# A change to a kernel

A Trainium2 kernel in Tile for eight cores. Each change is traced through the code before it is run; then its result is given, and at the end why.

## The inputs

From the reference program:

~~~python
D_MODEL = 1024
BATCH = 1
SEQ = 256
DEPTH = 2
GRID_W = 64
CTX_LEN = 256
N_MIXERS = 2
RET_HEADS = 4
RET_QK_DIM = D_MODEL // RET_HEADS
RET_V_DIM = 2 * D_MODEL // RET_HEADS
RET_CHUNK = 128
NAT_HEAD_DIM = 32
NAT_HEADS = D_MODEL // NAT_HEAD_DIM
NAT_WIN_ROWS = 8
NAT_WIN_COLS = 16
MLP_HIDDEN = 4 * D_MODEL
ROPE_BASE = 10000.0
LN_EPS = 1e-5
DN_ALPHA = (2.0 * DEPTH) ** 0.25
DN_BETA = (8.0 * DEPTH) ** -0.25
N_RET_LAYERS = (DEPTH + 1) // 2
N_NAT_LAYERS = DEPTH // 2
kernel_name = 'hybrid_retention_natten_dit'
_drawn_inputs = setup_float32
def setup_float32(seed: int = 0) -> dict:
    key = jax.random.key(0)
    ks = jax.random.split(key, 17)
    f32 = jnp.float32
    def nrm(k, shape, scale):
        return jax.random.normal(k, shape, f32) * scale
    qk_w = RET_HEADS * RET_QK_DIM
    v_w = RET_HEADS * RET_V_DIM
    base_decay = jnp.log(-jnp.log(1.0 - 2.0 ** (-5.0 - jnp.arange(RET_HEADS, dtype=f32))))
    return {
        'x': nrm(ks[0], (BATCH, SEQ, D_MODEL), 1.0),
        'c': nrm(ks[1], (BATCH, D_MODEL), 1.0),
        'ctx': nrm(ks[2], (BATCH, CTX_LEN, D_MODEL), 1.0),
        'c_ctx': nrm(ks[3], (D_MODEL,), 1.0),
        'ada_w': nrm(ks[4], (DEPTH, D_MODEL, 6 * D_MODEL), 0.5 * D_MODEL ** -0.5),
        'ada_b': nrm(ks[5], (DEPTH, 6 * D_MODEL), 0.02),
        'ret_w_in': nrm(ks[6], (N_RET_LAYERS, D_MODEL, 2 * qk_w + 2 * v_w), D_MODEL ** -0.5),
        'ret_w_o': nrm(ks[7], (N_RET_LAYERS, v_w, D_MODEL), DN_BETA * v_w ** -0.5),
        'ret_decay': base_decay + nrm(ks[8], (N_RET_LAYERS, 2, RET_HEADS), 0.1),
        'nat_w_in': nrm(ks[9], (N_NAT_LAYERS, D_MODEL, 3 * D_MODEL), D_MODEL ** -0.5),
        'nat_w_o': nrm(ks[10], (N_NAT_LAYERS, D_MODEL, D_MODEL), DN_BETA * D_MODEL ** -0.5),
        'nat_rpb': nrm(ks[11], (N_NAT_LAYERS, NAT_HEADS, 2 * NAT_WIN_ROWS - 1, 2 * NAT_WIN_COLS - 1), 0.1),
        'mlp_w1': nrm(ks[12], (DEPTH, D_MODEL, MLP_HIDDEN), D_MODEL ** -0.5),
        'mlp_w2': nrm(ks[13], (DEPTH, MLP_HIDDEN, D_MODEL), DN_BETA * MLP_HIDDEN ** -0.5),
        'ln_g': 1.0 + nrm(ks[14], (DEPTH, 2, D_MODEL), 0.02),
        'ln_b': nrm(ks[15], (DEPTH, 2, D_MODEL), 0.02),
    }
def setup_float32(seed=0):
    import zlib
    import numpy as np
    out = dict(_drawn_inputs(seed))
    spreads = {}
    factors = {'ada_b': 3.274, 'nat_rpb': 64.0}
    for name, (base, spread) in spreads.items():
        noise = np.random.default_rng([zlib.crc32(name.encode()), seed]).standard_normal(out[name].shape)
        drawn = base * np.exp(spread * noise) if base else spread * noise
        out[name] = jnp.asarray(drawn.astype(out[name].dtype))
    for name, factor in factors.items():
        out[name] = (out[name] * factor).astype(out[name].dtype)
    return out
def setup_inputs():
    return {k: jnp.asarray(v).astype(jnp.bfloat16) for k, v in setup_float32(0).items()}
~~~

## The kernel

This version passes the check below. Parts that the changes do not touch are left out, as marked.

~~~python
import numpy as np
import ml_dtypes
from concourse import mybir, bass
from concourse.libnrt import PhysicalAddress
BF = mybir.dt.bfloat16
F32 = mybir.dt.float32
ALU = mybir.AluOpType
ACT = mybir.ActivationFunctionType
AX = mybir.AxisListType
GROUPS = [list(range(8))]
ALPHA = (2.0 * 2) ** 0.25
EPS = 1e-5
# ... lines 13 to 23 left out
def _bf_consts():
    ident = np.eye(128, dtype=np.float32)
    se = np.zeros((128, 240), np.float32)
    sc = np.zeros((128, 176), np.float32)
# ... lines 28 to 30 left out
    flip = np.zeros((128, 128), np.float32)
    p_ = np.arange(128)
# ... lines 33 to 35 left out
    cs = np.clip(qc - 8, 0, 48)
    kc = np.arange(64)
    ok = (kc[None, :] >= cs[:, None]) & (kc[None, :] < cs[:, None] + 16)
    neg = np.where(ok, 0.0, -1e30)
    a_hi = float(np.float32(ALPHA).astype(ml_dtypes.bfloat16))
    out = [ident, se, sc, flip, neg, a_hi * ident, (ALPHA - a_hi) * ident]
    return np.concatenate(out, 1).astype(ml_dtypes.bfloat16)
def _f32_consts():
    p = np.arange(128)
# ... lines 45 to 51 stand in the diff
    r = (t // 64).astype(np.float32)[:, None] * inv
    c = (t % 64).astype(np.float32)[:, None] * inv
    half = (t >= 128).astype(np.float32)[:, None]
    return np.concatenate([np.cos(r), np.cos(c), np.sin(r), np.sin(c), half], 1).astype(np.float32)
def kernel(tc, ins, outs):
    import contextlib
    nc = tc.nc
    pid = nc.sync.partition_id()
# ... lines 60 to 66 left out
    pad_dram = nc.dram_tensor("rpb_pad", (64, 128), BF)
    with contextlib.ExitStack() as es:
        cst = es.enter_context(tc.sbuf_pool(name="cst", bufs=1))
        wts = es.enter_context(tc.sbuf_pool(name="wts", bufs=1))
        act = es.enter_context(tc.sbuf_pool(name="act", bufs=1))
        tmp = es.enter_context(tc.sbuf_pool(name="tmp", bufs=2))
# ... lines 73 to 75 left out
        def bank(shape, dt=F32, nm="bank"):
            return psp.tile(shape, dt, name=nm, tag="bank")
# ... lines 78 to 80 left out
        V, S_, P_, T_ = nc.vector, nc.scalar, nc.gpsimd, nc.tensor
        wz = cst.tile([128, 512], BF, name="wz")
        V.memset(wz[:], 0.0)
        wbank = wps.tile([128, 512], F32, name="wbank")
        def warm(n, cols=512):
            for _ in range(n):
                T_.matmul(wbank[:, 0:cols], lhsT=wz[:, 0:128], rhs=wz[:, 0:cols], start=True, stop=True)
        epsc = cst.tile([128, 1], F32, name="epsc")
        V.memset(epsc[:], EPS)
        pad = cst.tile([64, 128], BF, name="pad")
        V.memset(pad[:], 0.0)
        cvec = cst.tile([128, 2, 8], BF, name="cvec")
        S_.dma_start(out=cvec[:, 0], in_=ins["c"][0].rearrange("(p k) -> p k", p=128))
        S_.dma_start(out=cvec[:, 1], in_=ins["c_ctx"][:].rearrange("(p k) -> p k", p=128))
# ... lines 95 to 98 left out
        ab0a = cst.tile([128, 2], BF, name="ab0a")
        S_.dma_start(out=ab0a[:], in_=ins["ada_b"][0][bass.ds(pid_a * 256, 256)].rearrange("(b p) -> p b", p=128))
        cid = cst.tile([128, 128], BF, name="cid")
        S_.dma_start(out=cid[:], in_=bfc[:, 0:128])
        ident = cid[:]
        cb = cst.tile([128, 992], BF, name="cb")
# ... lines 105 to 110 left out
        wqk = wts.tile([128, 8, 2, 256], BF, name="wqk", tag="wqk")
        def load_wk(i):
            return nc.sync.dma_start(out=wqk[:, 4 * i:4 * i + 4, 1], in_=win[:, 4 * i:4 * i + 4, bass.ds(hh * 256 + 1024, 256)])
        load_wk(0)
        th = cst.tile([128, 2, 8], F32, name="th")
        S_.activation(th[:], cvec[:], ACT.Exp, scale=-1.0)
        V.tensor_scalar(out=th[:], in0=th[:], scalar1=1.0, scalar2=None, op0=ALU.add)
# ... lines 118 to 124 stand in the diff
        def ada_mm(w, nb):
            ps = bank([128, nb, 2], nm="ps_ada")
            for b in range(nb):
                for k in range(8):
                    T_.matmul(ps[:, b], lhsT=w[:, k, 128 * b:128 * b + 128], rhs=scv[:, k], start=(k == 0), stop=(k == 7))
            return ps
        def ada_send(ps, ab, nb, nm, st):
            mine = cst.tile([128, 2, nb], F32, name=f"mm{nm}")
            ev = V.tensor_tensor(out=mine[:], in0=ps[:].rearrange("p b v -> p v b"), in1=ab.unsqueeze(1).broadcast_to([128, 2, nb]), op=ALU.add)
            full = cst.tile([128, 2, 8, nb], F32, name=f"mf{nm}")
            with tc.collective(replica_groups=GROUPS, shared_outs=[full[:]], sems=1, stream=st) as cc:
                (r,) = cc.sems
                i = cc.remote_dma_broadcast_einops(full[:], mine[:], remote_sem=r, repeat="R p v b -> S p v R b")
                cc.wait_inc(r, i, acquire=[full[:]])
            return full[:].rearrange("p v r b -> p v (r b)"), ev
        warm(11)
        ps = ada_mm(aw0a, 2)
# ... lines 142 to 148 left out
        ij = cst.tile([64, 12, 2, 4, 16], BF, name="ij")
        for j in range(2):
            P_.tensor_copy(ij[:, :, j], ident[0:64, 0:48].rearrange("p (g c) -> p g c", c=4).unsqueeze(3).broadcast_to([64, 12, 4, 16]))
# ... lines 152 to 155 left out
        rope = cst.tile([128, 257], F32, name="rope")
        nc.sync.dma_start(out=rope[:], in_=ropec[bass.ds(jj * 128, 128), :])
        nc.sync.dma_start(out=fc[:, 0:132], in_=f32c[:, 0:132])
# ... lines 159 to 164 left out
        ab0b = cst.tile([128, 4], BF, name="ab0b")
        xT = act.tile([128, 2, 8, 128], BF, name="xT", tag="t4a")
        hT0 = act.tile([128, 2, 8, 128], BF, name="hT0", tag="t4b")
        for s in range(2):
            pt = bank([128, 8, 128], BF, nm="ps_xT")
            for k in range(8):
                T_.transpose(pt[:, k], xown[:, s, 128 * k:128 * k + 128], ident)
            if s == 0:
                V.tensor_copy(xT[:, s], pt[:])
            else:
                S_.copy(xT[:, s], pt[:])
            warm(2)
        nc.sync.dma_start(out=aw0b[:], in_=adw[0][:, :, bass.ds(pid * 512 + 2048, 512)])
        S_.dma_start(out=ab0b[:], in_=ins["ada_b"][0][bass.ds(pid_a * 512 + 2048, 512)].rearrange("(b p) -> p b", p=128))
        warm(4)
        op1 = cst.tile([128, 2, 8], F32, name="op1")
        V.tensor_scalar(out=op1[:], in0=mod0[:, :, 8:16], scalar1=1.0, scalar2=None, op0=ALU.add)
        for s in range(2):
            for k in range(8):
                if k not in (1, 4, 7):
                    V.tensor_scalar(out=hT0[:, s, k], in0=xT[:, s, k], scalar1=op1[:, s, k:k + 1], scalar2=mod0[:, s, k:k + 1], op0=ALU.mult, op1=ALU.add)
                else:
                    S_.activation(hT0[:, s, k], xT[:, s, k], ACT.Identity, scale=op1[:, s, k:k + 1], bias=mod0[:, s, k:k + 1])
        lam = cst.tile([128, 2], F32, name="lam")
        S_.activation(lam[:], dec[:], ACT.Exp)
        P_.tensor_scalar(out=lam[:], in0=lam[:], scalar1=-1.0, scalar2=None, op0=ALU.mult)
        lf, lb = lam[:, 0:1], lam[:, 1:2]
        sm = cst.tile([128, 12], F32, name="sm")
        P_.tensor_tensor(out=sm[:, 0:1], in0=lf, in1=J, op=ALU.mult)
        P_.tensor_scalar(out=sm[:, 1:2], in0=J, scalar1=-1.0, scalar2=1.0, op0=ALU.mult, op1=ALU.add)
        P_.tensor_tensor(out=sm[:, 1:2], in0=sm[:, 1:2], in1=lb, op=ALU.mult)
        P_.tensor_tensor(out=sm[:, 2:3], in0=sm[:, 0:1], in1=sm[:, 1:2], op=ALU.subtract)
        P_.tensor_tensor(out=sm[:, 3:4], in0=sm[:, 0:1], in1=sm[:, 1:2], op=ALU.add)
        P_.tensor_scalar(out=sm[:, 3:4], in0=sm[:, 3:4], scalar1=128.0, scalar2=None, op0=ALU.mult)
        P_.tensor_scalar(out=sm[:, 4:6], in0=lam[:], scalar1=256.0, scalar2=None, op0=ALU.mult)
        P_.tensor_scalar(out=sm[:, 6:7], in0=J, scalar1=256.0, scalar2=128.0, op0=ALU.mult, op1=ALU.add)
        P_.tensor_scalar(out=sm[:, 7:8], in0=J, scalar1=-256.0, scalar2=384.0, op0=ALU.mult, op1=ALU.add)
        P_.tensor_tensor(out=sm[:, 6:8], in0=sm[:, 6:8], in1=lam[:], op=ALU.mult)
        P_.tensor_scalar(out=sm[:, 8:9], in0=lb, scalar1=-1.0, scalar2=None, op0=ALU.mult)
# ... lines 204 to 208 left out
        P_.tensor_scalar(out=dpos, in0=diff, scalar1=0.0, scalar2=None, op0=ALU.max)
        P_.tensor_scalar(out=dneg, in0=diff, scalar1=0.0, scalar2=None, op0=ALU.min)
        def masks_act():
            S_.activation(e[0], dpos, ACT.Exp, scale=lf)
            S_.activation(e[1], dneg, ACT.Exp, scale=nlb)
            S_.activation(e[2], diff, ACT.Exp, scale=lf, bias=sm[:, 4:5])
            S_.activation(e[3], diff, ACT.Exp, scale=nlb, bias=sm[:, 5:6])
            S_.activation(e[4], diff, ACT.Exp, scale=lf, bias=sm[:, 6:7])
            S_.activation(e[5], diff, ACT.Exp, scale=nlb, bias=sm[:, 7:8])
            S_.activation(msk[:, 1, 0], diff, ACT.Exp, scale=sm[:, 2:3], bias=sm[:, 3:4])
        def masks_pool():
            P_.affine_select(out=e[0], in_=e[0], pattern=[[1, 128]], compare_op=ALU.is_ge, fill=0.0, base=0, channel_multiplier=-1)
            P_.affine_select(out=e[1], in_=e[1], pattern=[[-1, 128]], compare_op=ALU.is_ge, fill=0.0, base=0, channel_multiplier=1)
            P_.tensor_tensor(out=msk[:, 0, 0], in0=e[0], in1=e[1], op=ALU.add)
            P_.tensor_tensor(out=msk[:, 0, 1], in0=e[2], in1=e[3], op=ALU.add)
            P_.tensor_tensor(out=msk[:, 1, 1], in0=e[4], in1=e[5], op=ALU.add)
# ... lines 225 to 229 left out
        def proj(s, w, n=512, mid=None):
            ps = bank([128, n], nm="ps_proj")
            for k in range(8):
                if mid is not None and k in mid:
                    mid[k]()
                T_.matmul(ps[:], lhsT=hT0[:, s, k], rhs=w[:, k], start=(k == 0), stop=(k == 7))
# ... lines 236 to 238 left out
        def rope_lat(ps, i):
# ... lines 240 to 243 left out
            first = V.tensor_tensor(out=ra, in0=pv, in1=cosT, op=ALU.mult)
            V.tensor_tensor(out=rb, in0=pv, in1=sinT, op=ALU.mult)
            V.tensor_tensor(out=ov[:, :, 0], in0=ra[:, :, 0], in1=rb[:, :, 1], op=ALU.subtract)
            V.tensor_tensor(out=ov[:, :, 1], in0=ra[:, :, 1], in1=rb[:, :, 0], op=ALU.add)
            return first
        def qk_tr(i, s):
            pt = bank([128, 2, 128], BF, nm="ps_qkT")
            for d in range(2):
                T_.transpose(pt[:, d], qkb[:, s, i, 128 * d:128 * d + 128], ident)
            V.tensor_copy((kT if i else qT)[:, :, s], pt[:])
        psk = proj(0, wqk[:, :, 1], 256)
        ps = proj(1, wqk[:, :, 1], 256)
        S_.activation(qkb[:, 1, 1], ps[:], ACT.Copy)
        psq = proj(0, wqk[:, :, 0], 256)
        ps = proj(1, wqk[:, :, 0], 256)
        S_.copy(qkb[:, 1, 0], ps[:])
        rope_lat(psk, 1)
        rope_lat(psq, 0)
        ps = proj(0, wv[:])
        S_.copy(vv[:, 0], ps[:])
# ... lines 264 to 266 left out
        ps = proj(1, wv[:])
# ... lines 268 to 278 left out
        def silu_gate(ps):
            tg = tmp.tile([128, 512], F32, name="tg")
            S_.activation(tg[:], ps[:], ACT.Exp, scale=-1.0)
            S_.activation(tg[:], tg[:], ACT.Ln, bias=1.0)
            S_.activation(tg[:], tg[:], ACT.Exp, scale=-1.0)
            return tg, ps
        def silu_mul(s, t):
            V.tensor_tensor(out=sg[:, s], in0=t[0][:], in1=t[1][:], op=ALU.mult)
        g0 = silu_gate(proj(0, wg[:]))
        pada = ada_mm(aw0b, 4)
        mod0b, ev0b = ada_send(pada, ab0b[:], 4, "0b", 0)
        after(nc.sync.dma_start(out=cb[:, 128:992], in_=bfc[:, 128:992]), evkv)
        nc.sync.dma_start(out=fc[:, 132:388], in_=f32c[:, 132:388])
        xr = act.tile([128, 2, 256], BF, name="xr")
        for s in range(2):
            for j in range(2):
                v = ins[("x", "ctx")[s]][0][bass.ds(pid * 16 + 128 * j, 16), :]
# ... lines 296 to 301 stand in the diff
            for t_, nm in ((lng, "ln_g"), (lnb, "ln_b")):
                v = ins[nm].rearrange("a b (c f) -> c (a b) f", c=4)
                P_.dma_start(out=t_[0:64, n], in_=v[:, n].unsqueeze(1).broadcast_to([4, 16, 256]))
        for t_ in (lng, lnb):
            P_.dma_start(out=t_[64:128], in_=t_[0:64])
        w1, w2 = [], []
        def load_w1(l, dep=None):
            w = wts.tile([128, 8, 512], BF, name=f"w1_{l}", tag=("w10", "wqk")[l])
            d = nc.sync.dma_start(out=w[:], in_=ins["mlp_w1"][l].rearrange("(k p) n -> p k n", p=128))
            if dep is not None:
                after(d, dep)
            w1.append(w)
        def load_w2(l, dep=None):
            w = wts.tile([128, 4, 1024], BF, name=f"w2_{l}", tag=("w20", "wv")[l])
            d = nc.sync.dma_start(out=w[:], in_=ins["mlp_w2"][l].rearrange("(e p) n -> p e n", p=128))
            if dep is not None:
                after(d, dep)
            w2.append(w)
# ... lines 320 to 322 left out
        ab1 = cst.tile([128, 6], BF, name="ab1")
# ... lines 324 to 327 left out
        def mod_rows(l, parts, gates):
            mb = cst.tile([128, 64], BF, name=f"modbf{l}")
# ... lines 330 to 334 left out
        def mod_rows2(l, mb):
            pt = bank([64, 128], BF, nm="ps_modT")
            T_.transpose(pt[:], mb[:], ident)
            rows = cst.tile([64, 128], BF, name=f"modrows{l}")
            V.tensor_copy(rows[:], pt[:])
            return rows
        def row_pair(rows, x):
            ps = bank([128, 2, 2, 128], nm="ps_rows")
            for n in range(2):
                for u in range(2):
                    T_.matmul(ps[:, n, u], lhsT=ij[:, 2 * (x + n) + u].rearrange("p j c t -> p (j c t)"), rhs=rows[:], start=True, stop=True)
            return ps[:].rearrange("p n u f -> p n (u f)")
        def gate_mm(rows, r):
            pss = []
            for n in range(2):
                ps = bank([128, 4, 128], nm="ps_gate")
                for i in range(4):
                    T_.matmul(ps[:, i], lhsT=ident[0:64, r + 4 * n + i:r + 4 * n + i + 1].broadcast_to([64, 128]), rhs=rows[:], start=True, stop=True)
                pss.append(ps)
            return pss
        def gate_cp(pss, nm, tag=None):
            t_ = cst.tile([128, 1024], BF, name=nm, tag=tag or nm)
            for n in range(2):
                S_.copy(t_[:, 512 * n:512 * n + 512], pss[n][:].rearrange("p i f -> p (i f)"))
            return t_
        def gate_row(rows, r, nm, tag=None):
            return gate_cp(gate_mm(rows, r), nm, tag)
        def sel_e(c, j):
            o = 128 + 112 - (64 * j + 16 * c)
            return cb[:, o:o + 128]
        def sel_c(c):
            o = 368 + 48 - 16 * c
            return cb[:, o:o + 128]
        class Block:
# ... lines 369 to 371 left out
                self.dsts, self.n = dsts, 0
            def send(self, src, out=None, **kw):
                dst, sem = self.dsts[self.n], self.cc.sems[self.n]
                self.n += 1
                i = self.cc.remote_dma_broadcast_einops(dst[:] if out is None else out(dst), src, remote_sem=sem, **kw)
                self.cc.wait_inc(sem, i, acquire=[dst[:]])
                if self.n == len(self.dsts):
# ... lines 379 to 389 stand in the diff
            S_.activation(out, var, ACT.Ln, bias=epsc[:])
            S_.activation(out, out, ACT.Exp, scale=-0.5)
        S = act.tile([128, 2, 3, 128], BF, name="S")
        def scores(o, kt):
            ps = bank([128, 3, 128], nm="ps_s")
            for d in range(2):
                T_.matmul(ps[:, 0], lhsT=kt[:, d, 0], rhs=qT[:, d, 0], start=(d == 0), stop=(d == 1))
            for d in range(2):
                T_.matmul(ps[:, 1:3].rearrange("p a b -> p (a b)"), lhsT=kt[:, d, 1], rhs=qT[:, d].rearrange("p a b -> p (a b)"), start=(d == 0), stop=(d == 1))
            V.scalar_tensor_tensor(out=S[:, o, 0:2], in0=ps[:, 0:2], scalar=1.0 / 16.0, in1=msk[:, o], op0=ALU.mult, op1=ALU.mult)
            V.scalar_tensor_tensor(out=S[:, o, 2], in0=ps[:, 2], scalar=1.0 / 16.0, in1=msk[:, o, 0], op0=ALU.mult, op1=ALU.mult)
        scores(0, kT)
        scores(1, kTp)
        m0v = mod0b.rearrange("p v (n i) -> p v n i", n=4)
        xb = Block(1, rc_tile("c0", "rcB0"), *hT_tile("c0", "hTc0"), rc_tile("c1", "rcB1"), *hT_tile("c1", "hTc1"))
        mb0 = mod_rows(0, [(0, mod0b[:, 0, 8:24]), (16, mod0b[:, 1, 8:24])], (32, m0v[:, :, 0::3]))
        class LN:
            def __init__(self, nm, ax, ti, bf=False):
# ... lines 408 to 441 stand in the diff
                    f = slice(128 * u, 128 * u + 128)
                    V.scalar_tensor_tensor(out=self.hb[:, f], in0=self.t_[:, f], scalar=self.tot[:, 3:4], in1=B[:, f], op0=ALU.mult, op1=ALU.add)
# ... lines 444 to 450 stand in the diff
            def tr(self):
                self.pt = [bank([128, 128], BF, nm="ps_hT") for u in range(2)]
                for u in range(2):
                    T_.transpose(self.pt[u][:], self.hb[:, 128 * u:128 * u + 128], ident)
            def send(self, block):
                hT = []
                for u in range(2):
                    hs = act.tile([128, 128], BF, name=f"hs{self.nm}{u}")
                    self.ev = V.tensor_copy(hs[:], self.pt[u][:])
                    hT.append(block.gather(hs[:]))
                return hT
        onT, rst, on, omv = [], [], [], []
        def o_stats(s):
            st = act.tile([128, 6], F32, name=f"ost{s}")
            V.bn_stats(out=st[:], in_=po[s][:])
            mv = act.tile([128, 2], F32, name=f"omv{s}")
            V.bn_aggr(out=mv[:], in_=st[:])
            omv.append(mv)
            r_ = act.tile([128, 1], F32, name=f"orstd{s}")
            rstd_chain(r_[:], mv[:, 1:2])
            rst.append(r_)
        def on_mul(s):
            o_ = act.tile([128, 512], BF, name=f"on{s}", tag=f"PT{2 + s}")
            V.scalar_tensor_tensor(out=o_[:], in0=po[s][:], scalar=omv[s][:, 0:1], in1=sg[:, s], op0=ALU.subtract, op1=ALU.mult)
            on.append(o_)
        def on_tr(s):
            pt = bank([128, 4, 128], BF, nm="ps_onT")
            for e4 in range(4):
                T_.transpose(pt[:, e4], on[s][:, 128 * e4:128 * e4 + 128], ident)
            o_ = act.tile([128, 4, 128], BF, name=f"onT{s}", tag=f"PT{s}")
            S_.copy(o_[:], pt[:])
            onT.append(o_)
        def ab(nm, pair, li):
            a_ = cst.tile([128, 256], F32, name=f"A{nm}")
            b_ = cst.tile([128, 256], F32, name=f"B{nm}")
            V.scalar_tensor_tensor(out=a_[:], in0=pair[:, 1], scalar=1.0, in1=lng[:, li], op0=ALU.add, op1=ALU.mult)
            V.scalar_tensor_tensor(out=b_[:], in0=pair[:, 1], scalar=1.0, in1=lnb[:, li], op0=ALU.add, op1=ALU.mult)
            V.tensor_tensor(out=b_[:], in0=b_[:], in1=pair[:, 0], op=ALU.add)
            return a_, b_
        po = []
        def o_mm(s):
            ps = bank([128, 512], nm="ps_o")
# ... lines 493 to 496 left out
            for n, (o, b, v_) in enumerate(seq):
                T_.matmul(ps[:], lhsT=S[:, o, b], rhs=v_, start=(n == 0), stop=(n == len(seq) - 1))
            po.append(ps)
        silu_mul(0, g0)
        gt1, rws = [], []
        def head0():
            o_mm(0)
            o_stats(0)
        psg = proj(1, wg[:], 512, {4: head0, 6: lambda: rws.append(mod_rows2(0, mb0))})
        rows0 = rws[0]
# ... lines 507 to 517 stand in the diff
                if mid is not None and e4 == 2:
                    mid()
# ... lines 520 to 526 stand in the diff
        silu_mul(1, g1)
# ... lines 528 to 539 stand in the diff
        gmm = gate_mm(rows0, 48)
        lc[0].s2()
        lc[0].s3()
        gt1.append(gate_cp(gmm, "g1_1"))
        lc[0].n1(AB0[0][0][:])
        lc[0].n2(AB0[0][1][:])
        psy0 = y_mm(1, 0)
        lc[0].tr()
        hT1[0] = lc[0].send(xb)
# ... lines 549 to 551 left out
        rcs.append(xb.a2a(ys[1][:]))
        load_w2(0, evy1)
        load_aw1(3, 8)
        ax1[0] = lc[0].resid(0)
        AB0.append(ab("01", row_pair(rows0, 2), 0))
        gt2 = [gate_row(rows0, 40, "g2_0")]
        lc[1].begin()
# ... lines 559 to 562 left out
        def mlp1(l, hT, uT, m, mid=None):
            ps = bank([128, 2, 8, 16], nm="ps_u")
            for kk in range(8):
                if mid is not None and kk == 4:
                    mid()
                T_.matmul(ps[:], lhsT=w1[l][:, fblk(kk), 128 * m:128 * m + 128], rhs=rhs_k(hT, kk), start=(kk == 0), stop=(kk == 7))
            return square_relu(ps, uT, m)
        def square_relu(ps, uT, m):
            p_ = ps[:].rearrange("p j r t -> p (j r t)")
            ru = tmp.tile([128, 256], F32, name="ru")
            S_.activation(ru[:], p_, ACT.Relu)
            return V.tensor_tensor(out=uT[:, m].rearrange("p j r t -> p (j r t)"), in0=ru[:], in1=ru[:], op=ALU.mult)
        def mlp1_halves(l, hT, uT, mids):
            ps = [bank([128, 2, 8, 16], nm="ps_u") for m in range(4)]
            for u in range(2):
                for m in range(4):
                    if (u, m) in mids:
                        mids[u, m]()
                    for kk in range(4 * u, 4 * u + 4):
                        T_.matmul(ps[m][:], lhsT=w1[l][:, fblk(kk), 128 * m:128 * m + 128], rhs=rhs_k(hT, kk), start=(kk == 0), stop=(kk == 7))
                    if u == 1:
                        square_relu(ps[m], uT, m)
        def mlp2_mm(l, uT, j, mid=None):
            ps = [bank([128, 512], nm="ps_y2") for n in range(2)]
            for n, ms in ((0, (0, 1, 2)), (1, (0, 1, 2)), (0, (3,)), (1, (3,))) if j == 0 else ((0, (0, 1, 2, 3)), (1, (0, 1, 2, 3))):
                if mid is not None and ms == (3,) and n == 0:
                    mid()
                for m in ms:
                    T_.matmul(ps[n][:], lhsT=uT[:, m, j].rearrange("p r t -> p (r t)"), rhs=w2[l][:, m, 512 * n:512 * n + 512], start=(m == 0), stop=(m == 3))
# ... lines 592 to 609 stand in the diff
            lc[1].s3()
            lc[1].n1(AB0[1][0][:])
            lc[1].n2(AB0[1][1][:])
        mlp1_halves(0, hT1[0], uT[0], {(1, 0): lambda: gt2.append(gate_row(rows0, 56, "g2_1")), (1, 2): lc1a})
        lc1()
        nwin = ins["nat_w_in"][0].rearrange("(k p) n -> p k n", p=128)
        nw = wts.tile([128, 3, 8, 128], BF, name="nw", tag="wg")
        nwo = wts.tile([128, 1024], BF, name="nwo", tag="wo")
        def load_nw(i, dep=None):
            d = nc.sync.dma_start(out=nw[:, i], in_=nwin[:, :, bass.ds(pid * 128 + 1024 * i, 128)])
            if dep is not None:
                after(d, dep)
        rcm = [[None] * 2, [None] * 2]
        ps0 = mlp2_mm(0, uT[0], 0)
        mlp2_ev(ps0, ysm[0], 0, gt2[0])
        pada = ada_mm(aw1, 6)
        lc[1].tr()
        hT1[1] = lc[1].send(xb)
        mf1 = cst.tile([128, 2, 8, 6], F32, name="mf1")
        xb = Block(0, rc_tile("m00", "rcA0"), mf1, rc_tile("m01", "rcA1"))
        rcm[0][0] = xb.a2a(ysm[0][:, 0])
        mm1 = cst.tile([128, 2, 6], F32, name="mm1")
        V.tensor_tensor(out=mm1[:], in0=pada[:].rearrange("p b v -> p v b"), in1=ab1[:].unsqueeze(1).broadcast_to([128, 2, 6]), op=ALU.add)
        xb.send(mm1[:], repeat="R p v b -> S p v R b")
        ax1[1] = lc[1].resid(0)
        mod1 = mf1[:].rearrange("p v r b -> p v (r b)")
        ev01 = mlp2(0, uT[0], ysm[0], 1, gt2[0])
        rcm[0][1] = xb.a2a(ysm[0][:, 1])
        biasr = act.tile([128, 2, 4, 4, 64], BF, name="biasr", tag="t4e")
        for r in range(4):
            src = bass.AP(pad_dram, r * 16 * 128, [[1, 64], [128, 16], [1, 64]])
            d = nc.sync.dma_start(out=biasr[64 * (r % 2): 64 * (r % 2) + 64, r // 2].rearrange("p h i k -> p (h i) k"), in_=src)
            if r == 0:
                after(d, ev01)
        def bias_mask(j):
            b = biasr[:, j].rearrange("p h i k -> p (h i) k")
            P_.tensor_tensor(out=b, in0=b, in1=neg, op=ALU.add)
        le = [LN("e0", ax1[0], 0), LN("e1", ax1[1], 1)]
        hT2 = [None] * 2
# ... lines 649 to 654 stand in the diff
        nc.sync.dma_start(out=nwo[:], in_=ins["nat_w_o"][0])
        mlp1(0, hT1[1], uT[1], 1)
        m2 = []
        mlp1(0, hT1[1], uT[1], 2, lambda: m2.append(mod_rows2(1, mb1)))
        rows1 = m2[0]
# ... lines 660 to 666 stand in the diff
            le[0].s3()
            le[0].n1(AB1[0][0][:])
            le[0].n2(AB1[0][1][:])
        mlp1(0, hT1[1], uT[1], 3)
        bias_mask(0)
        le0()
        xb = Block(1, *hT_tile("e0", "hTe0"), rc_tile("m10", "rcB0"), rc_tile("m11", "rcB1"))
        pse = mlp2_mm(0, uT[1], 0)
        le[0].tr()
        hT2[0] = le[0].send(xb)
        mlp2_ev(pse, ysm[1], 0, gt2[1])
        rcm[1][0] = xb.a2a(ysm[1][:, 0])
        mlp2(0, uT[1], ysm[1], 1, gt2[1])
        rcm[1][1] = xb.a2a(ysm[1][:, 1])
        xe = Block(2, *hT_tile("e1", "hTe1"))
        g1n = gate_row(rows1, 48, "g1n", "g1_0")
        AB1.append(ab("11", row_pair(rows1, 2), 1))
        bias_mask(1)
        ax2 = le[0].resid(1)
        kN = act.tile([128, 2, 256], BF, name="kN")
        vN = act.tile([128, 4, 4, 33], BF, name="vN")
        P_.memset(vN[:, :, :, 32:33], 1.0)
        qz = act.tile([128, 4, 256], BF, name="qz", tag="qz")
        def nat_proj(i, s):
            ps = bank([128, 2, 8, 16], nm="ps_nat")
            for kk in range(8):
                T_.matmul(ps[:], lhsT=nw[:, i, fblk(kk)], rhs=rhs_k(hT2[s], kk), start=(kk == 0), stop=(kk == 7))
            return ps[:].rearrange("p j r t -> p (j r t)")
        def nat_v(s, ps=None):
            ps = nat_proj(2, s) if ps is None else ps
            vT = tmp.tile([128, 256], BF, name="vT")
            S_.copy(vT[:], ps)
            return vT
        def nat_vt(s, vT, eng):
            pt = bank([128, 2, 128], BF, nm="ps_vT")
            for j in range(2):
                T_.transpose(pt[:, j], vT[:, 128 * j:128 * j + 128], ident)
# ... lines 704 to 708 left out
        def score(j, hp, s, mid=None):
            ps = bank([128, 2, 256], nm="ps_sn")
            for i in range(2):
                h = 2 * hp + i
                if mid is not None and i == 1:
                    mid()
                T_.matmul(ps[:, i], lhsT=qz[:, h, 128 * j:128 * j + 128], rhs=kN[:, s], start=True, stop=(s == 1))
                if s == 0:
                    T_.matmul(ps[:, i], lhsT=flip, rhs=biasr[:, j, h].rearrange("p i k -> p (i k)"), start=False, stop=True)
            SC[j, hp, s] = ps
        def smax(j, hp, s):
            V.tensor_reduce(out=nmx[:, j, s, 2 * hp:2 * hp + 2], in_=SC[j, hp, s][:], axis=AX.X, op=ALU.max, negate=True)
        def sexp(j, hp, s):
            Pm = act.tile([128, 2, 256], BF, name=f"Pm{j}{hp}{s}")
            for i in range(2):
                h = 2 * hp + i
                S_.activation(Pm[:, i], SC[j, hp, s][:, i], ACT.Exp, bias=nmx[:, j, s, h:h + 1])
            Ps[j, hp, s] = Pm
        def ptr(j, hp, s, eng):
            pt = bank([128, 4, 128], BF, nm="ps_pT")
            for i in range(2):
                for k in range(2):
                    T_.transpose(pt[:, 2 * i + k], Ps[j, hp, s][:, i, 128 * k:128 * k + 128], ident)
            PT = act.tile([128, 4, 128], BF, name=f"PT{j}{hp}{s}", tag=f"PT{2 * j + hp}")
            if eng is not S_:
                eng.tensor_copy(PT[:], pt[:])
            else:
                S_.copy(PT[:], pt[:])
            PTs[j, hp, s] = PT
        def pv(j, hp, s):
            if s not in pso:
                pso[s] = bank([128, 2, 4, 33], nm="ps_on")
            for i in range(2):
                h = 2 * hp + i
                for k in range(2):
                    T_.matmul(pso[s][:, j, h], lhsT=PTs[j, hp, s][:, 2 * i + k], rhs=vN[:, 2 * s + k, h], start=(k == 0), stop=(k == 1))
        ysn = new_ys("n", "t4c")
        rcn = [None] * 2
        ol = act.tile([128, 2, 4, 33], F32, name="ol")
        def comb1a():
            mn = act.tile([128, 2, 4], F32, name="mn")
            V.tensor_tensor(out=mn[:], in0=nmx[:, :, 0], in1=nmx[:, :, 1], op=ALU.min)
            V.tensor_tensor(out=cmb[:], in0=mn[:].unsqueeze(2).broadcast_to([128, 2, 2, 4]), in1=nmx[:], op=ALU.subtract)
        def comb1b():
            S_.activation(cmb[:], cmb[:], ACT.Exp)
        oc = act.tile([128, 2, 4, 33], F32, name="oc")
        rs = act.tile([128, 2, 4], F32, name="rs")
        def weigh(s):
            out = (ol, oc)[s]
            for j in range(2):
                V.tensor_tensor(out=out[:, j], in0=pso[s][:, j], in1=cmb[:, j, s].unsqueeze(2).broadcast_to([128, 4, 33]), op=ALU.mult)
        def nat_o1():
            weigh(1)
            for j in range(2):
                V.tensor_tensor(out=oc[:, j], in0=ol[:, j], in1=oc[:, j], op=ALU.add)
# ... lines 764 to 766 left out
            for j in range(2):
                V.tensor_tensor(out=ob[j][:].rearrange("p (h d) -> p h d", h=4), in0=oc[:, j, :, 0:32], in1=rs[:, j].unsqueeze(2).broadcast_to([128, 4, 32]), op=ALU.mult)
            return ob
        def nat_o2(j, ob):
            pt = bank([128, 128], BF, nm="ps_obT")
            T_.transpose(pt[:], ob[:], ident)
            oT = act.tile([128, 128], BF, name=f"oT{j}")
            (S_.copy if j == 0 else V.tensor_copy)(oT[:], pt[:])
            return oT
        xn = []
        def nat_out(j, oT):
            for n in range(2):
# ... lines 779 to 794 stand in the diff
            S_.activation(qz[:, h], ps, ACT.Copy, scale=hm[:, h:h + 1])
# ... lines 796 to 801 stand in the diff
            le[1].tr()
            hT2.append(le[1].send(xe))
            xn.append(Block(0, rc_tile("n0", "rcA0"), rc_tile("n1", "rcA1"), *hT_tile("n", "hTc1")))
        score(0, 0, 0, e1_send)
        hT2[1] = hT2.pop()
        for h in range(2, 4):
            S_.activation(qz[:, h], ps, ACT.Copy, scale=hm[:, h:h + 1])
# ... lines 809 to 819 left out
        load_w1(1, le[1].ev)
        load_w2(1)
        P_.tensor_tensor(out=nwo[:], in0=nwo[:], in1=g1n[:], op=ALU.mult)
        psk, psv = [bank([128, 2, 8, 16], nm="ps_nat") for i in range(2)]
        def ctx_proj(i, ps, u):
            for kk in range(4 * u, 4 * u + 4):
                T_.matmul(ps[:], lhsT=nw[:, i, fblk(kk)], rhs=rhs_k(hT2[1], kk), start=(kk == 0), stop=(kk == 7))
# ... lines 827 to 864 left out
        pv(1, 1, 1)
        ob = nat_o1()
        warm(4)
        oT0 = nat_o2(0, ob[0])
        oT1 = nat_o2(1, ob[1])
        warm(1)
        nat_out(0, oT0)
# ... lines 872 to 882 stand in the diff
        ln.s3()
        ln.n1(AB2[0][:])
        ln.n2(AB2[1][:])
        warm(6)
# ... lines 887 to 892 stand in the diff
        u3 = new_u("2")
# ... lines 894 to 935 stand in the diff
        fin_add(1)
        fin_mean(0)
        fin_stats(1)
        x0 = fin_norm(0)
        fin_mean(1)
        fin_send(0, x0)
        fin_send(1, fin_norm(1))
        for j, engs in enumerate(((nc.sync,) * 4, (nc.scalar, nc.gpsimd, nc.sync, nc.scalar))):
            for c in range(4):
                engs[c].dma_start(out=ov[c, j], in_=og[64 * j + 16 * c:64 * j + 16 * c + 16])
~~~

## The check

Each version is built for the chip and then run in the instruction-level simulator with its race detector on. The run must end, and the outputs must be finite and agree with the reference within bounds. A version can fail by a data race, a semaphore race, a deadlock, NaN or inf, wrong values, a read of memory that it has not written, or a refusal by the build. The simulator fills memory that was never written with NaN and refuses most reads of bytes that still belong to an earlier tile. Tile gives a tile its slot at its first write; tiles of one tag take their slots in the order in which the code first writes them, while other ready work may be reordered; a deadlock over slots is found when the kernel is built.

## Change 1, to the kernel above

~~~diff
--- before.py
+++ after.py
@@ -45,7 +45,10 @@
     same = (p[:, None] // 64 == p[None, :] // 64) & (p[:, None] % 16 == p[None, :] % 16)
     diff = (p[None, :] - p[:, None]).astype(np.float32)
     hm = (p[:, None] // 32 == np.arange(4)[None, :]) * (32 ** -0.5)
-    return np.concatenate([diff, hm, same * (0.25 / 256.0), ALPHA * np.eye(128)], 1).astype(np.float32)
+    src = (p[:, None] // 16 % 2 == p[None, :] // 64) & (p[:, None] % 16 == p[None, :] % 16)
+    q = np.arange(192)
+    sre = (q[None, :] // 64 == 1) & (p[:, None] % 16 == q[None, :] % 16)
+    return np.concatenate([diff, hm, same / 1024.0, ALPHA * np.eye(128), src / 1024.0, sre / 1024.0], 1).astype(np.float32)
 def _rope_consts():
     inv = 1.0 / (10000.0 ** (np.arange(0, 128, 2, dtype=np.float32) / 128.0))
     t = np.arange(256)
@@ -118,7 +121,7 @@
         V.reciprocal(th[:], th[:])
         scv = cst.tile([128, 8, 2], BF, name="scv")
         V.tensor_tensor(out=scv[:].rearrange("p k v -> p v k"), in0=th[:], in1=cvec[:], op=ALU.mult)
-        fc = cst.tile([128, 388], F32, name="fc")
+        fc = cst.tile([128, 708], F32, name="fc")
         diff, hm, blk, aid = fc[:, 0:128], fc[:, 128:132], fc[:, 132:260], fc[:, 260:388]
         dec = cst.tile([128, 2], BF, name="dec")
         S_.dma_start(out=dec[:], in_=ins["ret_decay"][0].rearrange("a b -> b a").broadcast_to([128, 2]))
@@ -296,6 +299,7 @@
                 nc.sync.dma_start(out=xr[64 * j:64 * j + 64, s], in_=v.rearrange("t (c f) -> c t f", c=4))
         wo = wts.tile([128, 4, 1024], BF, name="wo", tag="wo")
         after(nc.sync.dma_start(out=wo[:], in_=ins["ret_w_o"][0].rearrange("(e p) n -> p e n", p=128)), ev0b)
+        nc.sync.dma_start(out=fc[:, 388:708], in_=f32c[:, 388:708])
         lng = cst.tile([128, 4, 256], BF, name="lng")
         lnb = cst.tile([128, 4, 256], BF, name="lnb")
         for n in range(4):
@@ -379,11 +383,17 @@
                     self.ctx.__exit__(None, None, None)
                 return dst
             def a2a(self, src):
-                return self.send(src, rearrange="R (S t) f -> S (R t) f", sizes={"S": 8, "t": 16})
+                return self.send(src.bitcast(F32), out=lambda d: d[:].bitcast(F32), rearrange="R (S t) f -> S (R t) f", sizes={"S": 8, "t": 16})
             def gather(self, src):
                 return self.send(src, out=lambda d: d[:].rearrange("p r j c t -> p r (j c t)"), repeat="R p f -> S p R f")
+        def row_sum(t, n):
+            return t[:, 1024 + 2 * n:1026 + 2 * n].bitcast(F32)
+        def row_sums(t):
+            return t[:, 1024:1028].bitcast(F32)
+        def sel_r(j):
+            return fc[:, 388:516] if j is None else fc[:, 516 + 64 - 64 * j:516 + 192 - 64 * j]
         def rc_tile(nm, tag):
-            return act.tile([128, 1024], BF, name=f"rc{nm}", tag=tag)
+            return act.tile([128, 1028], BF, name=f"rc{nm}", tag=tag)
         def hT_tile(nm, tag):
             return [act.tile([128, 8, 2, 4, 16], BF, name=f"hT{nm}{u}", tag=f"{tag}{u}") for u in "ab"]
         def rstd_chain(out, var):
@@ -408,34 +418,41 @@
                 self.nm, self.ax, self.ti = nm, ax, ti
                 self.ps = None
                 self.bf = bf
+            def pre(self):
+                nm = self.nm
+                self.axs = act.tile([128, 2], F32, name=f"axs{nm}")
+                P_.memset(self.axs[:, 1:2], 0.0)
+                j_ = tmp.tile([128, 256], BF, name="axj")
+                V.tensor_scalar(out=j_[:], in0=self.ax, scalar1=ALPHA, scalar2=0.0, op0=ALU.mult, op1=ALU.add, accum_out=self.axs[:, 0:1])
             def begin(self):
                 self.ps = bank([128, 256], nm="ps_red")
+                self.pm = bank([128, 3], nm="ps_st")
+                T_.matmul(self.pm[:, 0:2], lhsT=blk, rhs=self.axs[:], start=True, stop=False)
                 if self.bf:
                     T_.matmul(self.ps[:], lhsT=cb[:, 736:864], rhs=self.ax, start=True, stop=False)
                     T_.matmul(self.ps[:], lhsT=cb[:, 864:992], rhs=self.ax, start=False, stop=False)
                 else:
                     T_.matmul(self.ps[:], lhsT=aid, rhs=self.ax, start=True, stop=False)
-            def add(self, rc, sel, last):
+            def add(self, rc, sel, selr, last):
                 for c in range(4):
                     T_.matmul(self.ps[:], lhsT=sel(c), rhs=rc[:, 256 * c:256 * c + 256], start=False, stop=(last and c == 3))
+                T_.matmul(self.pm[:, 0:2], lhsT=selr, rhs=row_sums(rc), start=False, stop=last)
             def s1(self):
-                self.mv = [act.tile([128, 1], F32, name=f"mv{self.nm}{i}") for i in range(2)]
-                V.tensor_reduce(out=self.mv[0][:], in_=self.ps[:], axis=AX.X, op=ALU.add)
+                self.mv = act.tile([128, 1], F32, name=f"mv{self.nm}")
+                self.tot = act.tile([128, 4], F32, name=f"tot{self.nm}")
                 sq = tmp.tile([128, 256], BF, name="sqs")
-                S_.activation(sq[:], self.ps[:], ACT.Square, accum_out=self.mv[1][:])
+                S_.activation(sq[:], self.ps[:], ACT.Square, accum_out=self.mv[:])
+                V.tensor_scalar(out=self.tot[:, 0:1], in0=self.pm[:, 0:1], scalar1=self.pm[:, 1:2], scalar2=None, op0=ALU.add)
+                V.tensor_scalar(out=self.tot[:, 1:2], in0=self.tot[:, 0:1], scalar1=self.tot[:, 0:1], scalar2=-1.0, op0=ALU.mult, op1=ALU.mult)
             def s2(self):
-                self.pm = bank([128, 2], nm="ps_st")
-                for i in range(2):
-                    T_.matmul(self.pm[:, i:i + 1], lhsT=blk, rhs=self.mv[i][:], start=True, stop=True)
+                T_.matmul(self.pm[:, 2:3], lhsT=blk, rhs=self.mv[:], start=True, stop=True)
             def s3(self):
-                tot = act.tile([128, 4], F32, name=f"tot{self.nm}")
-                V.tensor_scalar(out=tot[:, 2:3], in0=self.pm[:, 0:1], scalar1=self.pm[:, 0:1], scalar2=self.pm[:, 1:2], op0=ALU.mult, op1=ALU.subtract)
-                V.tensor_scalar(out=tot[:, 2:3], in0=tot[:, 2:3], scalar1=-1.0, scalar2=0.0, op0=ALU.mult, op1=ALU.max)
+                tot = self.tot
+                V.tensor_scalar(out=tot[:, 2:3], in0=self.pm[:, 2:3], scalar1=tot[:, 1:2], scalar2=0.0, op0=ALU.add, op1=ALU.max)
                 rstd_chain(tot[:, 3:4], tot[:, 2:3])
-                self.tot = tot
             def n1(self, A):
                 self.t_ = tmp.tile([128, 256], F32, name="lnt")
-                V.scalar_tensor_tensor(out=self.t_[:], in0=self.ps[:], scalar=self.pm[:, 0:1], in1=A, op0=ALU.subtract, op1=ALU.mult)
+                V.scalar_tensor_tensor(out=self.t_[:], in0=self.ps[:], scalar=self.tot[:, 0:1], in1=A, op0=ALU.subtract, op1=ALU.mult)
             def n2(self, B):
                 self.hb = act.tile([128, 256], BF, name=f"hb{self.nm}", tag=f"hb{self.ti}")
                 for u in range(2):
@@ -444,7 +461,7 @@
             def resid(self, li):
                 nm = self.nm
                 z = act.tile([128, 256], F32, name=f"z{nm}", tag=f"z{self.ti}")
-                V.tensor_scalar(out=z[:], in0=self.ps[:], scalar1=self.pm[:, 0:1], scalar2=self.tot[:, 3:4], op0=ALU.subtract, op1=ALU.mult)
+                V.tensor_scalar(out=z[:], in0=self.ps[:], scalar1=self.tot[:, 0:1], scalar2=self.tot[:, 3:4], op0=ALU.subtract, op1=ALU.mult)
                 P_.tensor_tensor(out=z[:], in0=z[:], in1=lng[:, li], op=ALU.mult)
                 P_.tensor_tensor(out=z[:], in0=z[:], in1=lnb[:, li], op=ALU.add)
                 return z[:]
@@ -507,11 +524,14 @@
         on_mul(0)
         o_mm(1)
         on_tr(0)
+        lc = [LN(f"c{s}", xr[:, s], s, bf=True) for s in range(2)]
+        for s in range(2):
+            lc[s].pre()
         gt1.append(gate_row(rows0, 32, "g1_0"))
         g1 = silu_gate(psg)
         o_stats(1)
         rcs = []
-        ys = [act.tile([128, 1024], BF, name=f"ys{s}", tag=f"uT{s}") for s in range(2)]
+        ys = [act.tile([128, 1028], BF, name=f"ys{s}", tag=f"ysr{s}") for s in range(2)]
         def y_mm(s, n, mid=None):
             ps = bank([128, 512], nm="ps_y")
             for e4 in range(4):
@@ -520,7 +540,7 @@
                 T_.matmul(ps[:], lhsT=onT[s][:, e4], rhs=wo[:, e4, 512 * n:512 * n + 512], start=(e4 == 0), stop=(e4 == 3))
             return ps
         def y_ev(s, n, ps):
-            return V.scalar_tensor_tensor(out=ys[s][:, 512 * n:512 * n + 512], in0=ps[:], scalar=rst[s][:], in1=gt1[s][:, 512 * n:512 * n + 512], op0=ALU.mult, op1=ALU.mult)
+            return V.scalar_tensor_tensor(out=ys[s][:, 512 * n:512 * n + 512], in0=ps[:], scalar=rst[s][:], in1=gt1[s][:, 512 * n:512 * n + 512], op0=ALU.mult, op1=ALU.mult, accum_out=row_sum(ys[s], n))
         y_ev(0, 0, y_mm(0, 0))
         evy0 = y_ev(0, 1, y_mm(0, 1))
         rcs.append(xb.a2a(ys[0][:]))
@@ -528,12 +548,11 @@
         on_mul(1)
         load_w1(0, evy0)
         load_aw1(0, 3)
-        lc = [LN(f"c{s}", xr[:, s], s, bf=True) for s in range(2)]
         hT1, ax1 = [None] * 2, [None] * 2
         rp0 = row_pair(rows0, 0)
         lc[0].begin()
         warm(2)
-        lc[0].add(rcs[0], sel_c, True)
+        lc[0].add(rcs[0], sel_c, sel_r(None), True)
         lc[0].s1()
         AB0 = [ab("00", rp0, 0)]
         on_tr(1)
@@ -592,18 +611,18 @@
             return ps
         def mlp2_ev(ps, ys, j, gt):
             for n in range(2):
-                ev = V.tensor_tensor(out=ys[:, j, 512 * n:512 * n + 512], in0=ps[n][:], in1=gt[:, 512 * n:512 * n + 512], op=ALU.mult)
+                ev = V.scalar_tensor_tensor(out=ys[:, j, 512 * n:512 * n + 512], in0=ps[n][:], scalar=1.0, in1=gt[:, 512 * n:512 * n + 512], op0=ALU.mult, op1=ALU.mult, accum_out=row_sum(ys[:, j], n))
             return ev
         def mlp2(l, uT, ys, j, gt):
             return mlp2_ev(mlp2_mm(l, uT, j), ys, j, gt)
         def new_u(nm):
             return act.tile([128, 4, 2, 8, 16], BF, name=f"uT{nm}", tag=f"uT{int(nm) % 2}")
         def new_ys(nm, tag):
-            return act.tile([128, 2, 1024], BF, name=f"ysm{nm}", tag=tag)
+            return act.tile([128, 2, 1028], BF, name=f"ysm{nm}", tag=tag)
         uT = [new_u("0"), new_u("1")]
         ysm = [new_ys("m00", "t4b"), new_ys("m01", "t4a")]
         def lc1a():
-            lc[1].add(rcs[1], sel_c, True)
+            lc[1].add(rcs[1], sel_c, sel_r(None), True)
             lc[1].s1()
         def lc1():
             lc[1].s2()
@@ -649,6 +668,8 @@
         mb1 = mod_rows(1, [(0, mod1[:, 0, 0:16]), (16, mod1[:, 1, 0:16]), (32, mod1[:, 0, 24:40])],
                          (48, mod1[:, 0:1].rearrange("p v (n i) -> p v n i", n=6)[:, :, 2::3]))
         evu = mlp1(0, hT1[1], uT[1], 0)
+        for t in le:
+            t.pre()
         load_nw(1, evu)
         load_nw(0)
         load_nw(2)
@@ -660,7 +681,7 @@
         AB1 = [ab("10", row_pair(rows1, 0), 1)]
         le[0].begin()
         for j in range(2):
-            le[0].add(rcm[0][j], lambda c, j=j: sel_e(c, j), j == 1)
+            le[0].add(rcm[0][j], lambda c, j=j: sel_e(c, j), sel_r(j), j == 1)
         le[0].s1()
         def le0():
             le[0].s2()
@@ -779,16 +800,16 @@
                 ps = bank([128, 512], nm="ps_yn")
                 T_.matmul(ps[:], lhsT=oT[:], rhs=nwo[:, 512 * n:512 * n + 512], start=True, stop=True)
                 if n == 1:
-                    V.tensor_copy(ysn[:, j, 512:1024], ps[:])
+                    V.tensor_scalar(out=ysn[:, j, 512:1024], in0=ps[:], scalar1=1.0, scalar2=0.0, op0=ALU.mult, op1=ALU.add, accum_out=row_sum(ysn[:, j], 1))
                 else:
-                    S_.copy(ysn[:, j, 512 * n:512 * n + 512], ps[:])
+                    S_.activation(ysn[:, j, 0:512], ps[:], ACT.Copy, accum_out=row_sum(ysn[:, j], 0))
             rcn[j] = xn[0].a2a(ysn[:, j])
         pairs = [(0, 0), (0, 1), (1, 0), (1, 1)]
         le[1].begin()
         ps = nat_proj(1, 0)
         S_.copy(kN[:, 0], ps)
         for j in range(2):
-            le[1].add(rcm[1][j], lambda c, j=j: sel_e(c, j), j == 1)
+            le[1].add(rcm[1][j], lambda c, j=j: sel_e(c, j), sel_r(j), j == 1)
         le[1].s1()
         ps = nat_proj(0, 0)
         for h in range(2):
@@ -796,6 +817,8 @@
         le[1].s2()
         le[1].s3()
         le[1].n1(AB1[1][0][:])
+        ln = LN("n", ax2, 0)
+        ln.pre()
         le[1].n2(AB1[1][1][:])
         vT = nat_v(0)
         def e1_send():
@@ -872,11 +895,10 @@
         nat_out(1, oT1)
         AB2 = ab("2", row_pair(rows1, 4), 2)
         g2n = gate_row(rows1, 56, "g2n", "g1_1")
-        ln = LN("n", ax2, 0)
         ln.begin()
         warm(2)
         for j in range(2):
-            ln.add(rcn[j], lambda c, j=j: sel_e(c, j), j == 1)
+            ln.add(rcn[j], lambda c, j=j: sel_e(c, j), sel_r(j), j == 1)
         ln.s1()
         warm(4)
         ln.s2()
@@ -887,6 +909,8 @@
         ln.tr()
         hT3 = ln.send(xn[0])
         ax3 = ln.resid(2)
+        lf_ = LN("f", ax3, 0)
+        lf_.pre()
         warm(6)
         og = act.tile([128, 8, 256], BF, name="og", tag="t4e")
         xf = Block(1, rc_tile("f0", "rcB0"), rc_tile("f1", "rcB1"), og[0:64], og[64:128])
@@ -894,42 +918,46 @@
         ys3 = new_ys("m1", "t4d")
         mlp1_halves(1, hT3, u3, {})
         fps, fpm = [], []
-        fmv = [act.tile([128, 1], F32, name=f"fmv{i}") for i in range(2)]
-        ftot, fhb = act.tile([128, 2], F32, name="ftot"), act.tile([128, 256], BF, name="fhb")
+        fmv = act.tile([128, 1], F32, name="fmv")
+        ftot, fhb = act.tile([128, 4], F32, name="ftot"), act.tile([128, 256], BF, name="fhb")
+        def fin_begin(j):
+            fps.append(bank([128, 256], nm="ps_f"))
+            fpm.append(bank([128, 3], nm="ps_fst"))
+            T_.matmul(fpm[j][:, 0:2], lhsT=blk, rhs=lf_.axs[:], start=True, stop=False)
+            T_.matmul(fps[j][:], lhsT=aid, rhs=ax3, start=True, stop=False)
         def fin_add(j):
             for c in range(4):
                 T_.matmul(fps[j][:], lhsT=sel_e(c, j), rhs=rc3[j][:, 256 * c:256 * c + 256], start=False, stop=(c == 3))
+            T_.matmul(fpm[j][:, 0:2], lhsT=sel_r(j), rhs=row_sums(rc3[j]), start=False, stop=True)
         def fin_stats(j):
             h = slice(64 * j, 64 * j + 64)
-            V.tensor_reduce(out=fmv[0][h], in_=fps[j][h], axis=AX.X, op=ALU.add)
+            m, t_ = fpm[j], ftot
             sq = tmp.tile([128, 256], BF, name="sqs")
-            S_.activation(sq[h], fps[j][h], ACT.Square, accum_out=fmv[1][h])
+            S_.activation(sq[h], fps[j][h], ACT.Square, accum_out=fmv[h])
+            V.tensor_scalar(out=t_[h, 0:1], in0=m[h, 0:1], scalar1=m[h, 1:2], scalar2=None, op0=ALU.add)
+            V.tensor_scalar(out=t_[h, 1:2], in0=t_[h, 0:1], scalar1=t_[h, 0:1], scalar2=-1.0, op0=ALU.mult, op1=ALU.mult)
         def fin_mean(j):
             h = slice(64 * j, 64 * j + 64)
-            fpm.append(bank([128, 2], nm="ps_fst"))
-            for i in range(2):
-                T_.matmul(fpm[j][:, i:i + 1], lhsT=blk[h], rhs=fmv[i][h], start=True, stop=True)
+            T_.matmul(fpm[j][:, 2:3], lhsT=blk[h], rhs=fmv[h], start=True, stop=True)
         def fin_norm(j):
             h = slice(64 * j, 64 * j + 64)
             m, t_ = fpm[j], ftot
-            V.tensor_scalar(out=t_[h, 0:1], in0=m[h, 0:1], scalar1=m[h, 0:1], scalar2=m[h, 1:2], op0=ALU.mult, op1=ALU.subtract)
-            V.tensor_scalar(out=t_[h, 0:1], in0=t_[h, 0:1], scalar1=-1.0, scalar2=0.0, op0=ALU.mult, op1=ALU.max)
-            S_.activation(t_[h, 1:2], t_[h, 0:1], ACT.Ln, bias=epsc[h])
-            S_.activation(t_[h, 1:2], t_[h, 1:2], ACT.Exp, scale=-0.5)
+            V.tensor_scalar(out=t_[h, 2:3], in0=m[h, 2:3], scalar1=t_[h, 1:2], scalar2=0.0, op0=ALU.add, op1=ALU.max)
+            S_.activation(t_[h, 3:4], t_[h, 2:3], ACT.Ln, bias=epsc[h])
+            S_.activation(t_[h, 3:4], t_[h, 3:4], ACT.Exp, scale=-0.5)
             x = tmp.tile([128, 256], F32, name="lnt")
-            V.scalar_tensor_tensor(out=x[h], in0=fps[j][h], scalar=m[h, 0:1], in1=lng[h, 3], op0=ALU.subtract, op1=ALU.mult)
+            V.scalar_tensor_tensor(out=x[h], in0=fps[j][h], scalar=t_[h, 0:1], in1=lng[h, 3], op0=ALU.subtract, op1=ALU.mult)
             return x
         def fin_send(j, x):
             h, t_ = slice(64 * j, 64 * j + 64), ftot
-            V.scalar_tensor_tensor(out=fhb[h], in0=x[h], scalar=t_[h, 1:2], in1=lnb[h, 3], op0=ALU.mult, op1=ALU.add)
+            V.scalar_tensor_tensor(out=fhb[h], in0=x[h], scalar=t_[h, 3:4], in1=lnb[h, 3], op0=ALU.mult, op1=ALU.add)
             xf.send(fhb[h], repeat="R p f -> S p R f")
         rc3 = []
         for j in range(2):
             mlp2(1, u3, ys3, j, g2n)
             rc3.append(xf.a2a(ys3[:, j]))
         for j in range(2):
-            fps.append(bank([128, 256], nm="ps_f"))
-            T_.matmul(fps[j][:], lhsT=aid, rhs=ax3, start=True, stop=False)
+            fin_begin(j)
         ov = outs[0][0].rearrange("(j r t) (c f) -> c j t r f", j=2, r=8, c=4)
         fin_add(0)
         fin_stats(0)
~~~

### Trace

1. The hunks, in order.
 - `_f32_consts`: appends `src` (128 columns) and `sre` (192 columns); `same` is now divided by 1024.
 - `fc` grows from 388 to 708 F32 columns; a third sync-queue DMA loads 388:708.
 - `a2a` moves F32 views. `row_sum`, `row_sums` and `sel_r` are new; `rc_tile` has 1028 columns.
 - - `LN`: new `pre`; `begin` opens bank `pm` [128,3]; `add` takes `selr`; `s1`, `s3`, `n1` and `resid` use `tot`.
 - `lc` is created earlier with `pre`; `ys` gets 1028 columns and tag `ysr{s}`; `y_ev` gains `accum_out`.
 - `mlp2_ev`, `new_ys` and `nat_out` gain row sums; the `add` calls, the `le` pre-calls and the placement of `ln` change.
 - Final norm: `lf_`, `fin_begin`, and rewritten stats, mean and norm.

2. Constants. The widths are 128+4+128+128 = 388, then 388:516 for `src` and 516:708 for `sre`; the total is 708. `0.25/256` equals 1/1024, so `blk` is unchanged. `sel_r(0)` is `fc[:, 580:708]`, q = 64..191, so output m = 0..63 has q//64 == 1. `sel_r(1)` is 516:644, q = 0..127, so m = 64..127 has it. An offset of 64 preserves m%16. Both slices are in bounds. The declaration of `f32c` is left out, so whether its shape follows the array is not visible.

3. Is the row mapping right? `R (S t) f -> S (R t) f` puts source R, token t on partition 16R+t. The MLP `rc` tile for j sums over R for each t, and `sel_r(j)` sends p%16 = t to m = 64j+16c+t for all four c. That is the LN layout set by `xr[64 * j:...]` with `c t f`. For retention, `sel_r(None)` sends source R to half R%2. It is right if core R handles token half R%2; the lines defining `jj` and `sc` are left out. `sel_c(c)` slides a 176-column table by 48-16c, which has room for just two 64-wide halves, so nothing printed contradicts it.

4. Are all 1028 columns written before the send? `row_sum(t, n)` is columns 1024+2n..1026+2n, so n = 0 and n = 1 fill 1024:1028. `y_ev` runs for both n at s = 0; for s = 1 the `y_ev` calls are left out, but `evy1` comes from them. `mlp2_ev` loops over both n. `nat_out` gives n = 0 to ScalarE and n = 1 to VectorE, on disjoint four-byte words. Byte offsets are 2048+4n, and for j = 1 they are 2056+2048+4n = 4104+4n, all multiples of 4, so the alignment rule that the Trainium skill states for SBUF operands holds. The F32 view has 514 elements in both source and destination, so the DMA makes no cast. Finite BF16 pairs also cannot form an F32 NaN, since the exponent comes from the upper BF16 value.

5. Arithmetic. `pre` gives axs[:,0] = ALPHA times the sum of 256 columns, and column 1 is memset to 0 on GpSimd. Either reading of the accumulator (a plain sum, or op1 = add from 0.0) gives the same sum. `pm[:,0]` is the residual part plus the n = 0 sums, and `pm[:,1]` the n = 1 sums; `tot0` is their total, the mean. `tot1` = -mean². `s3` gives max(E[x²] - mean², 0), and `n1` subtracts `tot0`. The sign flip of the old code is gone consistently. If sums are taken before BF16 rounding, the mean differs only by averaged rounding error. For `scalar_tensor_tensor` the second op is mult; the printed lines do not settle whether its accumulator adds. If it did not, the values would be wrong. A plain sum is the ordinary meaning, as with `ACT.Square`.

6. PSUM written bits. The group on `pm[:, 0:2]` starts in `begin` and stops in `add` with `last`. `s2` then writes `pm[:, 2:3]` with `start=True`, which clears bits over the whole bank and quadrants, as the Trainium skill's PSUM page states. Could that break the first group? It has stopped, only bits are cleared, and `s1` has copied the mean to `tot`. Later reads touch column 2 alone. VectorE reading `pm` in `s1` and TensorE writing it in `s2` share a bank, and Tile orders same-bank pairs of two engines. No race results.

7. Operand rules. `s1` takes `pm[:, 0:1]` as tensor and `pm[:, 1:2]` as pointer scalar, both PSUM; the skill's PSUM page says pointer scalars do not count against the limit of one PSUM input. The new matmuls are F32 on both sides, with K = 128 and two moving columns. `fin_mean` uses K = 64 starting at partition 0 or 64. `accum_out` targets are all F32.

8. Bank slots. The pool lines are left out; eight banks less `wbank` leave at most seven. `lc[1].begin()` now holds 2 instead of 1, `mlp1_halves` writes 4 `ps_u`, and `gate_row` at (1, 0) wants 2: eight in total. Does this deadlock? The first `ps_gate` takes slot seven; `S_.copy` of half 0 needs only its four matmuls and frees it, and then the second is written. It is a stall, not a cycle.

9. Other peaks. Around `lc[0]`: `rp0` 1, the LN 2, `ps_onT` 1 and `gmm` 2 make 6, then `psy0`. `le[0]`: the `pm` bank is free after `s3`, leaving red 1, `pse` 2 and tr 2. `le[1]` also drops `pm` at `s3`, earlier than before, when `n1` still read it. The final norm holds four banks after the `mlp2` banks are evicted. No cycle appears.

10. SBUF slots. `ys` leaves tag `uT{s}`, so `uT` no longer waits for it. Tags z0 and z1: `le` `pre` reads `ax1` before `le[0].resid(1)` rewrites z0. `ln.pre` reads `ax2` after that write and before `ln.resid(2)`. `lf_.pre` reads `ax3` after it. The `axj` tile is scratch with no reader. Growth is about 1280 B for `fc`, 4112 for `ysr` and 1024 for `axj`; the total cannot be formed.

11. Constants in time? `lc[0].add` reads `fc[:, 388:516]`, loaded by the sync DMA placed after `wo`; Tile makes the matmul wait for it. `lc` moves earlier, but `xr` is loaded well before. All five printed `add` calls carry the new argument.

12. Final norm. `fmv` and `ftot` are written by halves h = 0:64 and 64:128. `fin_begin` runs before `fin_add(0)`, `fin_stats(j)` reads after the stop, and `fin_mean(j)` writes column 2 of its own bank. `fin_norm` writes columns 2 and 3, and `fin_send` reads column 3. The indices agree throughout.

13. Weighing. No fault was met. The riskiest new access is the transported row-sum tail, closed by `accum_out=row_sum(...)` for both n and by the matching 514-element views. The bank pressure in step 8 resolves through `S_.copy`. Residual doubt lies in the accumulator meaning, the hidden `f32c` shape, the hidden core mapping and the unseen SBUF total. The forecast is a pass.

Verdict before the run: it passes the check (chance of passing: 81 in 100).

### Result

The version passed the check.

## Why change 1 passed

A near version produced NaN or inf:

~~~text
concourse.bass_interp.WorkerFailure: Worker process crashed during simulation: 2 (exit code 1), 5 (exit code 1), 8 (exit code 1)
Worker 2 raised bass_rust.NonfiniteError: ys0_684 has 1 nan elements, 0.006079766536964981%
(The other workers' errors are in this exception's `raised`, and on stderr.)
~~~

From that version to this one:

~~~diff
--- before.py
+++ after.py
@@ -384,5 +384,5 @@
                 return dst
             def a2a(self, src):
-                return self.send(src, rearrange="R (S t) f -> S (R t) f", sizes={"S": 8, "t": 16})
+                return self.send(src.bitcast(F32), out=lambda d: d[:].bitcast(F32), rearrange="R (S t) f -> S (R t) f", sizes={"S": 8, "t": 16})
             def gather(self, src):
                 return self.send(src, out=lambda d: d[:].rearrange("p r j c t -> p r (j c t)"), repeat="R p f -> S p R f")
~~~

The risky place is the tail of `ys`: `accum_out=row_sum(ys[s], n)` puts F32 sums into columns 1024:1028 of a BF16 tile. Seen as BF16, the low 16 bits of a sum are arbitrary mantissa bits. If eight of them land where BF16 keeps its exponent and are all ones, a finite sum shows a NaN, or an infinity if the seven bits below are all zero.

The near version sent the tile under its BF16 type, and the message counts "1 nan elements" in `ys0_684`. Its percentage is one in 16448 = 16 x 1028, the size of one receiver's slice. The message names no column, but the passing version sends the same bytes and its outputs are finite. A NaN in the payload or in the upper half of a sum would have reached the norm, so the element is the low half of a row sum.

The passing `a2a` sends `src.bitcast(F32)` into `d[:].bitcast(F32)`. The tail is then read as the F32 values it holds. Each payload pair takes its exponent from its upper BF16 value, so finite data stay finite. Both views have 514 elements per row, so the same bytes travel.

The deciding rule follows from the message and the repair: the percentage counts BF16 elements, and the same bytes pass under F32, so the simulator tests elements under the type of the access. The Trainium skill lists a cast where source and destination dtypes differ or the destination is float32r, and neither holds here, so the BF16 send would probably have moved the same bytes on a chip; not run.

The trace in hindsight. The forecast was right. Step 4 decided it: matching 514-element views, no cast, and "Finite BF16 pairs also cannot form an F32 NaN". It covered the payload under F32 but never asked what the F32 sums look like under BF16, which is the reason for the bitcast.



The pass settles for this test the doubts of steps 2, 3, 5 and 10: the shape of `f32c`, the core-to-half mapping, the meaning of `accum_out` with mult, and the SBUF total. Those, and the bank count in step 8, rested on left-out lines or on the ordinary meaning of an operand.

To carry over. When F32 words are packed into the tail of a BF16 tile and sent along, check under which dtype each transfer reads them: the low half of a finite F32 can be a BF16 NaN, while finite BF16 pairs read as F32 stay finite.
